# A change to a kernel

A Trainium2 kernel in Tile. Each change is traced through the code before it is run; then its result is given, and at the end why.

## The inputs

From the reference program:

~~~python
D_MODEL = 1024
BATCH = 1
SEQ = 2048
DEPTH = 2
N_MIXERS = 3
BLOCK = 128
NORM_EPS = 1e-6
SB_HEADS = 16
SB_HEAD_DIM = 64
SB_WIDTH = SB_HEADS * SB_HEAD_DIM
MLA_HEADS = 8
MLA_NOPE_DIM = 128
MLA_ROPE_DIM = 64
MLA_QK_DIM = MLA_NOPE_DIM + MLA_ROPE_DIM
MLA_V_DIM = 128
MLA_Q_RANK = 256
MLA_KV_RANK = 128
MLA_WIDTH = MLA_HEADS * MLA_V_DIM
ROPE_THETA = 10000.0
SWA_HEADS = 16
SWA_KV_HEADS = 4
SWA_GROUP = SWA_HEADS // SWA_KV_HEADS
SWA_HEAD_DIM = 64
SWA_WINDOW = 128
SWA_WIDTH = SWA_HEADS * SWA_HEAD_DIM
kernel_name = 'hybrid_sb_mla_swa_gated_trunk'
_drawn_inputs = setup_inputs
def setup_inputs(seed: int = 0) -> dict:
    key = jax.random.key(seed)
    ks = jax.random.split(key, 24)
    sb_in = 4 * SB_WIDTH
    mla_in = MLA_Q_RANK + MLA_KV_RANK + MLA_ROPE_DIM + MLA_WIDTH
    swa_in = SWA_WIDTH + 2 * SWA_KV_HEADS * SWA_HEAD_DIM + SWA_WIDTH
    return {
        'x': jax.random.normal(ks[0], (BATCH, SEQ, D_MODEL), jnp.float32),
        'l0_norm': _gain(ks[1], D_MODEL),
        'l0_w_in': _dense(ks[2], D_MODEL, sb_in),
        'l0_w_out': _dense(ks[3], SB_WIDTH, D_MODEL),
        'l1_norm': _gain(ks[4], D_MODEL),
        'l1_w_in': _dense(ks[5], D_MODEL, mla_in),
        'l1_q_a_norm': _gain(ks[6], MLA_Q_RANK),
        'l1_w_uq': _dense(ks[7], MLA_Q_RANK, MLA_HEADS * MLA_QK_DIM),
        'l1_kv_a_norm': _gain(ks[8], MLA_KV_RANK),
        'l1_w_ukv': _dense(ks[9], MLA_KV_RANK, MLA_HEADS * (MLA_NOPE_DIM + MLA_V_DIM)),
        'l1_q_head_norm': _gain(ks[10], MLA_QK_DIM),
        'l1_k_head_norm': _gain(ks[11], MLA_QK_DIM),
        'l1_w_out': _dense(ks[12], MLA_WIDTH, D_MODEL),
        'l2_norm': _gain(ks[13], D_MODEL),
        'l2_w_in': _dense(ks[14], D_MODEL, swa_in),
        'l2_q_head_norm': _gain(ks[15], SWA_HEAD_DIM),
        'l2_k_head_norm': _gain(ks[16], SWA_HEAD_DIM),
        'l2_sinks': 0.5 * jax.random.normal(ks[17], (SWA_HEADS,), jnp.float32),
        'l2_w_out': _dense(ks[18], SWA_WIDTH, D_MODEL),
        'l3_norm': _gain(ks[19], D_MODEL),
        'l3_w_in': _dense(ks[20], D_MODEL, sb_in),
        'l3_w_out': _dense(ks[21], SB_WIDTH, D_MODEL),
    }
def setup_inputs(seed=0):
    import zlib
    import numpy as np
    out = dict(_drawn_inputs(seed))
    spreads = {}
    factors = {'l0_norm': 4.636,
     'l1_norm': 8.0,
     'l1_q_a_norm': 8.0,
     'l1_kv_a_norm': 8.0,
     'l1_q_head_norm': 8.0,
     'l1_k_head_norm': 8.0}
    for name, (base, spread) in spreads.items():
        noise = np.random.default_rng([zlib.crc32(name.encode()), seed]).standard_normal(out[name].shape)
        drawn = base * np.exp(spread * noise) if base else spread * noise
        out[name] = __import__('jax').numpy.asarray(drawn.astype(out[name].dtype))
    for name, factor in factors.items():
        out[name] = (out[name] * factor).astype(out[name].dtype)
    return out
~~~

## The kernel

This version passes the check below.

~~~python
import math
from contextlib import ExitStack, contextmanager
import numpy as np
import concourse.bass as bass
import concourse.tile as tile
from concourse import mybir
from concourse._compat import with_exitstack
from concourse.masks import make_identity
F32 = mybir.dt.float32
F32R = mybir.dt.float32r
BF16 = mybir.dt.bfloat16
AF = mybir.ActivationFunctionType
ALU = mybir.AluOpType
AX = mybir.AxisListType
PSUM = bass.MemoryType.PSUM
DRAM = bass.MemoryType.DRAM
P = 128
D = 1024
KD = D // P
EPS = 1e-6
NEG = -1.0e30
G = 512
HP0 = 8
H1 = 8
QK1 = 192
class Ref:
    def __init__(self, buf, box, chain=()):
        self.buf, self.box, self.chain = buf, box, chain
    def _with(self, f):
        return Ref(self.buf, self.box, self.chain + (f,))
    def __getitem__(self, idx):
        return self._with(lambda a: a[idx])
    def bitcast(self, dt):
        return self._with(lambda a: a.bitcast(dt))
    def rearrange(self, *args, **kw):
        return self._with(lambda a: a.rearrange(*args, **kw))
    def unsqueeze(self, n):
        return self._with(lambda a: a.unsqueeze(n))
    def broadcast_to(self, shape):
        return self._with(lambda a: a.broadcast_to(shape))
    def resolve(self):
        a = self.buf.tile
        for f in self.chain:
            a = f(a)
        return a
class Buf:
    def __init__(self, shape, ring=None, make=None, tile=None):
        self.shape, self.ring, self.make, self.tile = shape, ring, make, tile
        self.writes, self.reads = [], []
        self.left, self.end = 0, 0.0
    def __getitem__(self, idx):
        idx = idx if isinstance(idx, tuple) else (idx,)
        box = []
        for d, n in enumerate(self.shape):
            i = idx[d] if d < len(idx) else slice(None)
            box.append((i, i + 1) if isinstance(i, int) else i.indices(n)[:2])
        return Ref(self, box, (lambda a: a[idx],))
    def all(self):
        return Ref(self, [(0, n) for n in self.shape])
class Pool:
    def __init__(self, open_, after=(), below=()):
        self.open_, self.after, self.below = open_, after, below
        self.rings, self.left, self.end, self.guard, self.pool = {}, 0, 0.0, None, None
    def tile(self, shape, dt, tag, bufs=1, spare=None):
        if tag not in self.rings:
            self.rings[tag] = Ring(self, bufs, spare)
        ring = self.rings[tag]
        b = Buf(shape, ring, lambda: self.pool.tile(shape, dt, tag=tag, name=tag, bufs=ring.bufs))
        ring.queue.append(b)
        return b
    def ready(self):
        return self.pool is not None or all(p.left == 0 for p in self.after)
    def start(self):
        return max([p.end for p in self.after], default=0.0) if self.pool is None else 0.0
    def enter(self):
        if self.pool is None:
            for p in self.below:
                p.enter()
            for p in self.after:
                if p.guard is not None:
                    p.guard.__exit__(None, None, None)
                    p.guard = None
            self.guard = self.open_()
            self.pool = self.guard.__enter__()
class Ring:
    def __init__(self, pool, bufs, spare):
        self.pool, self.bufs, self.spare = pool, bufs, spare
        self.queue, self.at, self.free = [], 0, [0.0] * bufs
class Op:
    __slots__ = ("eng", "dur", "calls", "deps", "succ", "prio", "ready", "bufs", "idx", "lat")
class Sched:
    LAT = {"pe": 120.0, "act": 120.0, "dve": 180.0, "pool": 150.0, "sp": 2000.0}
    WINDOW = 6000
    def __init__(self):
        self.ops, self.cur, self.pools = [], None, []
    def pool(self, open_, after=(), below=()):
        p = Pool(open_, after, below)
        self.pools.append(p)
        return p
    def add(self, eng, dur, call, outs, ins):
        op = self.cur
        if not isinstance(op, Op):
            op = Op()
            op.eng, op.dur, op.calls, op.deps, op.succ, op.bufs = eng, 0.0, [], set(), [], []
            op.idx = op.prio = len(self.ops)
            op.ready = 0.0
            op.lat = self.LAT[eng]
            self.ops.append(op)
            if self.cur is not None:
                self.cur = op
        op.dur += dur
        op.calls.append(call)
        for refs, write in ((ins, False), (outs, True)):
            for r in refs:
                b = r.buf
                hit = lambda box: all(x0 < y1 and y0 < x1 for (x0, x1), (y0, y1) in zip(box, r.box))
                for box, o in b.writes:
                    if o is not op and hit(box):
                        op.deps.add(o)
                if write:
                    for box, o in b.reads:
                        if o is not op and hit(box):
                            op.deps.add(o)
                if b.ring is not None and b not in op.bufs:
                    op.bufs.append(b)
                    b.left += 1
                    b.ring.pool.left += 1
                (b.writes if write else b.reads).append((r.box, op))
        return op
    @contextmanager
    def group(self):
        self.cur = False
        yield
        self.cur = None
    def spread(self, a, b, lo, hi):
        for i in range(a, b):
            self.ops[i].prio = lo + (i - a + 0.5) / max(b - a, 1) * (hi - lo)
    def issue(self):
        ops = self.ops
        count = {}
        for op in ops:
            count[op] = len(op.deps)
            for d in op.deps:
                d.succ.append(op)
        free = {e: 0.0 for e in self.LAT}
        bus = 0.0
        avail = {e: [] for e in self.LAT}
        held = [op for op in ops if not count[op]]
        done, first, seen = set(), 0, 0
        held.reverse()
        later = []
        while first < len(ops):
            limit = first + self.WINDOW
            while held and held[-1].idx < limit:
                op = held.pop()
                avail[op.eng].append(op)
            if later:
                rest = []
                for op in later:
                    if op.idx < limit:
                        avail[op.eng].append(op)
                    else:
                        rest.append(op)
                later = rest
            best = None
            for e, ready in avail.items():
                pick = None
                for op in ready:
                    t = max(free[e], op.ready)
                    ok = True
                    new = [b for b in op.bufs if b.tile is None]
                    for b in new:
                        r = b.ring
                        m = sum(c.ring is r for c in new)
                        head = any(b is c for c in r.queue[r.at:r.at + m])
                        need = m if head or r.spare is None else m + r.spare
                        if not ((head or r.spare is not None) and len(r.free) >= need and r.pool.ready()):
                            ok = False
                            break
                        t = max(t, sorted(r.free)[m - 1], r.pool.start())
                    if not ok:
                        continue
                    key = (max(t, free[e] + 30.0), op.prio)
                    if pick is None or key < pick[0]:
                        pick = (key, t, op)
                if pick is not None and (best is None or pick[1] < best[1]):
                    best = pick
            if best is None:
                raise RuntimeError("no instruction can be issued")
            _, t, op = best
            avail[op.eng].remove(op)
            for b in op.bufs:
                if b.tile is not None:
                    continue
                r = b.ring
                r.free.remove(min(r.free))
                r.pool.enter()
                b.tile = b.make()
                while r.at < len(r.queue) and r.queue[r.at].tile is not None:
                    r.at += 1
            for c in op.calls:
                c()
            if op.eng == "sp":
                bus = max(bus, t) + op.dur
                free["sp"] = max(t + 475.0, bus - 2000.0)
                end = bus
            else:
                end = free[op.eng] = t + op.dur
            fin = end + op.lat
            for b in op.bufs:
                b.left -= 1
                b.end = max(b.end, fin)
                b.ring.pool.left -= 1
                b.ring.pool.end = max(b.ring.pool.end, t)
                if b.left == 0:
                    b.ring.free.append(b.end)
            for s in op.succ:
                count[s] -= 1
                s.ready = max(s.ready, fin)
                if not count[s]:
                    later.append(s)
            done.add(op)
            while first < len(ops) and ops[first] in done:
                first += 1
        for p in reversed(self.pools):
            if p.guard is not None:
                p.guard.__exit__(None, None, None)
                p.guard = None
def R(x):
    if isinstance(x, Buf):
        return x.tile
    return x.resolve() if isinstance(x, Ref) else x
def refs(*xs):
    return [x.all() if isinstance(x, Buf) else x for x in xs if isinstance(x, (Buf, Ref))]
class Chip:
    def __init__(self, nc, sched):
        self.nc, self.s = nc, sched
        self.eng = {"dve": nc.vector, "pool": nc.gpsimd}
    def mm(self, out, l, r, start, stop, n=G):
        self.s.add("pe", max(n / 2.4, 107.0) + 3.0,
                   lambda: self.nc.tensor.matmul(R(out), lhsT=R(l), rhs=R(r), start=start, stop=stop),
                   refs(out), refs(l, r))
    def turn(self, out, src, ident):
        self.s.add("pe", 109.0, lambda: self.nc.tensor.transpose(R(out), R(src), R(ident)), refs(out), refs(src, ident))
    def act(self, out, src, func, n=G, bias=None, scale=None, accum=None):
        def call():
            kw = {}
            if bias is not None:
                kw["bias"] = R(bias)
            if scale is not None:
                kw["scale"] = R(scale)
            if accum is not None:
                kw["accum_out"] = R(accum)
            self.nc.scalar.activation(R(out), R(src), func, **kw)
        extra = len(refs(bias, scale)) + (accum is not None)
        self.s.add("act", 60.0 + 0.833 * n + 93.0 * extra, call, refs(out, accum), refs(src, bias, scale))
    def tt(self, eng, out, a, b, op, n=G):
        ns = 70.0 + 1.045 * n if eng == "dve" else 155.0 + 2.1 * n
        self.s.add(eng, ns, lambda: self.eng[eng].tensor_tensor(out=R(out), in0=R(a), in1=R(b), op=op),
                   refs(out), refs(a, b))
    def pow(self, out, a, b, n):
        self.s.add("pool", 300.0 + 165.0 * n,
                   lambda: self.nc.gpsimd.tensor_tensor(out=R(out), in0=R(a), in1=R(b), op=ALU.pow),
                   refs(out), refs(a, b))
    def ts(self, eng, out, a, s1, s2, op0=ALU.mult, op1=ALU.mult, n=G):
        ns = 60.0 + 0.6 * n if eng == "dve" else 90.0 + 1.3 * n
        self.s.add(eng, ns, lambda: self.eng[eng].tensor_scalar(out=R(out), in0=R(a), scalar1=R(s1), scalar2=R(s2),
                                                                op0=op0, op1=op1),
                   refs(out), refs(a, s1, s2))
    def stt(self, out, a, s, b, op0, op1, n=G, accum=None):
        def call():
            kw = {} if accum is None else {"accum_out": R(accum)}
            self.nc.vector.scalar_tensor_tensor(out=R(out), in0=R(a), scalar=R(s), in1=R(b), op0=op0, op1=op1, **kw)
        self.s.add("dve", 130.0 + 1.045 * n, call, refs(out, accum), refs(a, s, b))
    def scan(self, out, a, b, init, n=G):
        self.s.add("dve", 90.0 + 2.1 * n,
                   lambda: self.nc.vector.tensor_tensor_scan(R(out), R(a), R(b), initial=R(init), op0=ALU.mult,
                                                             op1=ALU.bypass),
                   refs(out), refs(a, b, init))
    def reduce(self, out, src, op, n=G, negate=False):
        kw = {"negate": True} if negate else {}
        self.s.add("dve", 75.0 + 1.03 * n,
                   lambda: self.nc.vector.tensor_reduce(out=R(out), in_=R(src), axis=AX.X, op=op, **kw),
                   refs(out), refs(src))
    def recip(self, out, src):
        self.s.add("dve", 80.0, lambda: self.nc.vector.reciprocal(R(out), R(src)), refs(out), refs(src))
    def copy(self, eng, out, src, n=G):
        ns = 70.0 + 1.045 * n if eng == "dve" else 120.0 + 3.3 * n
        self.s.add(eng, ns, lambda: self.eng[eng].tensor_copy(R(out), R(src)), refs(out), refs(src))
    def fill(self, out, v):
        self.s.add("pool", 40.0, lambda: self.nc.gpsimd.memset(R(out), v), refs(out), [])
    def dma(self, out, src, kb):
        self.s.add("sp", kb * 1024 / 360.0 + 100.0, lambda: self.nc.sync.dma_start(out=R(out), in_=R(src)),
                   refs(out), refs(src))
HLS = ((0, 0), (0, 1), (1, 0))
@with_exitstack
def trunk(ctx: ExitStack, tc: tile.TileContext, x, w0, wo0, g0, g1, wlat, wgate, gqa, gkva,
          wuq, wukv, gqn, gkn, gqp, gkp, cosd, sins, wo1, out):
    nc = tc.nc
    S = x.shape[0]
    NT = S // P
    NG = S // G
    ctx.enter_context(tc.manual_schedule())
    sched = Sched()
    C = Chip(nc, sched)
    def sb(name, side="left", after=(), below=()):
        return sched.pool(lambda: tc.tile_pool(name=name, bufs=1, side=side, reuse_waits="tile"), after, below)
    const = sb("const")
    ps = sched.pool(lambda: tc.tile_pool(name="ps", bufs=1, space=PSUM))
    dram = ctx.enter_context(tc.tile_pool(name="dram", bufs=1, space=DRAM))
    def scratch(shape, name):
        return Buf(shape, tile=dram.tile(shape, F32, name=name))
    def bank(tag):
        bufs, spare = {"z": (3, None), "t": (2, 1), "av": (1, None), "pj": (2, 1)}[tag]
        return ps.tile([P, G], F32, tag, bufs, spare)
    xn_d = scratch([NG, KD, P, 2, G], "xn_d")
    y_d = scratch([NG, P, HP0, 2, G], "y_d")
    x1_d = scratch([NT, P, D], "x1_d")
    g1_d = scratch([NG, 8, P, G], "g1_d")
    c_d = scratch([NG, P, 3, 2, G], "c_d")
    y1_d = scratch([NG, P, H1, 2, G], "y1_d")
    ident = const.tile([P, P], F32, "ident")
    identb = const.tile([P, P], BF16, "identb")
    sched.add("pool", 1000.0, lambda: make_identity(nc, R(ident)), refs(ident), [])
    C.copy("dve", identb, ident, P)
    mtmp = const.tile([P, P], F32, "mtmp")
    masks = []
    for m, base in enumerate((-1, 0)):
        mask = const.tile([P, P], BF16, f"mask{m}")
        C.fill(mtmp, 0.0)
        sched.add("pool", 300.0,
                  lambda base=base: nc.gpsimd.affine_select(out=R(mtmp), in_=R(mtmp), compare_op=ALU.is_ge, fill=NEG,
                                                            base=base, pattern=[[-1, P]], channel_multiplier=1),
                  refs(mtmp), refs(mtmp))
        C.copy("dve", mask, mtmp, P)
        masks.append(mask)
    half = const.tile([P, 8], F32, "half")
    C.fill(half, -0.5)
    gsb0 = const.tile([P, KD], F32, "gsb0")
    gsb1 = const.tile([P, KD], F32, "gsb1")
    def split(hi, lo, src, n=G, gain=None):
        C.act(hi, src, AF.Copy, n, scale=gain)
        if gain is None:
            C.tt("dve", lo, src, hi.bitcast(F32), ALU.subtract, n)
        else:
            C.stt(lo, src, gain, hi.bitcast(F32), ALU.mult, ALU.subtract, n)
    def split_sb(hi, lo, src, n, eng="pool"):
        C.act(hi, src, AF.Copy, n)
        C.tt(eng, lo, src, hi.bitcast(F32), ALU.subtract, n)
    def rstd(pl, ss, n, dim, name):
        v = pl.tile([P, n], F32, name + "v", 2)
        C.ts("pool", v, ss, 1.0 / dim, EPS, ALU.mult, ALU.add, n)
        r = pl.tile([P, n], F32, name + "r", 2)
        C.pow(r, v, half[:, :n], n)
        return r
    def norm_scale(pl, xts, jtag, jbufs, mixed=False):
        for i in range(4):
            ss = pl.tile([P, 1], F32, "nss", 4)
            junk = pl.tile([P, D], BF16, jtag, jbufs)
            if mixed and i % 2:
                C.stt(junk, xts[i], 1.0, xts[i], ALU.mult, ALU.mult, D, accum=ss)
            else:
                C.act(junk, xts[i], AF.Square, D, accum=ss)
            r = rstd(pl, ss, 1, D, "n")
            if mixed and i % 2:
                C.ts("dve", xts[i], xts[i], r, 1.0, n=D)
            elif mixed:
                C.act(xts[i], xts[i], AF.Copy, D, scale=r)
            else:
                C.ts("pool", xts[i], xts[i], r, 1.0, n=D)
    def norm_turn(xts, gain, dst, j, tag):
        for k in range(KD):
            tb = bank(tag)
            with sched.group():
                for i in range(4):
                    C.turn(tb[:, i * P:(i + 1) * P], xts[i][:, k * P:(k + 1) * P], ident)
            t = dst(k)
            split(t[:, 0, :], t[:, 1, :], tb, gain=gain[:, k:k + 1])
            C.dma(xn_d[j, k], t.all().bitcast(F32), 512)
    def unit(acc, w, xk, n=G, after=None):
        for k in range(KD):
            with sched.group():
                for m, (a, b) in enumerate(HLS):
                    C.mm(acc, w(a, k), xk(k, b), k == 0 and m == 0, k == KD - 1 and m == 2, n)
            if after:
                after(k)
    pw = sb("pw", "right")
    pk = sb("pk", below=(const,))
    pa = sb("pa", below=(pk,))
    XB = KD + 2
    ws, kv, xq, cur = {}, {}, {}, {}
    def load_w(hp, u):
        w = pw.tile([P, 2, KD, P], F32R, "w", 4)
        for k in range(0, KD, 2):
            raw = pw.tile([P, 2, P], F32, "wraw", 4)
            C.dma(raw, w0[hp, u, :, k:k + 2, :], 128)
            split_sb(w[:, 0, k:k + 2], w[:, 1, k:k + 2], raw, 2 * P)
        ws[hp, u] = w
    def xn_tile():
        return pw.tile([P, 2, G], F32R, "xn", XB)
    def load_xn(hp, j, k):
        t = xn_tile()
        C.dma(t.all().bitcast(F32), xn_d[j, k], 512)
        xq[hp, j, k] = t
    def load_x(j):
        if j < 2:
            xt = pa.tile([P, 4, D], F32, "at", 2)
            xts = [xt[:, i, :] for i in range(4)]
        else:
            xts = [pk.tile([P, D], F32, ("ks", "vv")[i % 2], 5).all() for i in range(4)]
        for i in range(4):
            C.dma(xts[i], x[(4 * j + i) * P:(4 * j + i + 1) * P, :], 512)
        return xts
    def xn_dst(j):
        def dst(k):
            xq[0, j, k] = xn_tile()
            return xq[0, j, k]
        return dst
    stages = [(hp, j) for hp in range(HP0) for j in range(NG)]
    def proj0(n):
        hp, j = stages[n]
        nxt = stages[n + 1] if n + 1 < len(stages) else None
        def mul(u, after=None):
            acc = bank("pj")
            w = ws[hp, u]
            unit(acc, lambda a, k: w[:, a, k, :], lambda k, b: xq[hp, j, k][:, b, :], after=after)
            if j == NG - 1 and hp + 1 < HP0:
                load_w(hp + 1, u)
            return acc
        acc = mul(0)
        qd = pk.tile([P, 2, 2, G], F32R, "qd", 2)
        for h in range(2):
            lo_, hi_ = slice(64 * h, 64 * h + 64), slice(64 - 64 * h, 128 - 64 * h)
            split(qd[lo_, h, 0, :], qd[lo_, h, 1, :], acc[lo_, :])
            C.dma(qd[hi_, h].bitcast(F32), qd[lo_, h].bitcast(F32), 256)
        acc = mul(1)
        ks = pk.tile([P, 2, G], F32R, "ks", 5)
        for h in range(2):
            lo_, hi_ = slice(64 * h, 64 * h + 64), slice(64 - 64 * h, 128 - 64 * h)
            split(ks[lo_, h, :], ks[hi_, h, :], acc[lo_, :])
        acc = mul(2)
        vt = pa.tile([P, G], F32, "tmp", 2)
        C.act(vt, acc, AF.Copy)
        tb = bank("pj")
        with sched.group():
            for c in range(4):
                C.turn(tb[:, c * P:(c + 1) * P], vt[:, c * P:(c + 1) * P], ident)
        vv = pk.tile([P, 4, 4, 64], F32R, "vv", 5)
        tv = tb.all().rearrange("p (c h d) -> p c h d", c=4, h=2)
        split(vv[:, :, 0::3, :], vv[:, :, 1:3, :], tv)
        def ahead(k):
            if nxt and nxt[0] > 0:
                if k == 0:
                    for e in range(XB - KD):
                        load_xn(*nxt, e)
                if k + XB - KD < KD:
                    load_xn(*nxt, k + XB - KD)
        acc = mul(3, ahead)
        sg = pa.tile([P, G], F32, "tmp", 2)
        C.act(sg, acc, AF.Sigmoid)
        gt = pa.tile([P, G], F32, "gt", 2)
        C.tt("dve", gt, acc, sg, ALU.mult)
        kv[hp, j] = (ks, vv)
        cur[hp, j] = (qd, gt)
    def attn0(hp, j):
        qd, gt = cur[hp, j]
        y = pa.tile([P, G], F32, "y")
        for h in range(2):
            av = bank("av")
            prev = {}
            for g in range(j, -1, -1):
                ks, vv = kv[hp, g]
                diag = g == j
                at = pa.tile([P, 2, 4, G], F32R, "at", 2)
                for rt in range(4):
                    W = (rt + 1) * P if diag else G
                    z = bank("z")
                    with sched.group():
                        for l in range(2):
                            C.mm(z[:, :W], qd[:, h, l, rt * P:(rt + 1) * P], ks[:, h, :W], l == 0,
                                 l == 1 and not diag, W)
                        if diag:
                            C.mm(z[:, W - P:W], identb, masks[0], False, True, P)
                    a = pa.tile([P, G], F32, "a", 5)
                    C.act(a[:, :W], z[:, :W], AF.Sigmoid, W, scale=0.125)
                    C.act(z[:, :W], z[:, :W], AF.Sigmoid, W, scale=-0.125)
                    pp = pa.tile([P, G + 8], F32, "pp", 3)
                    C.scan(pp[:, 0:W][:, ::-1], z[:, 0:W][:, ::-1], a[:, 0:W][:, ::-1], 1.0 if diag else prev[rt].all(), W)
                    if diag:
                        C.fill(pp[:, W:W + 1], 1.0)
                    else:
                        C.copy("pool", pp[:, W:W + 1], prev[rt], 1)
                    C.tt("pool", a[:, :W], a[:, :W], pp[:, 1:W + 1], ALU.mult, W)
                    if g > 0:
                        prev[rt] = pa.tile([P, 1], F32, "cy", 8)
                        C.copy("pool", prev[rt], pp[:, 0:1], 1)
                    tb = bank("t")
                    n = W // P
                    with sched.group():
                        for c in range(n):
                            C.turn(tb[:, c * P:(c + 1) * P], a[:, c * P:(c + 1) * P], ident)
                    tv = tb[:, :W].rearrange("p (c t) -> p c t", t=P)
                    split(at[:, 0, 0:n, rt * P:(rt + 1) * P], at[:, 1, 0:n, rt * P:(rt + 1) * P], tv, W)
                for c in range(4):
                    t0 = c * P if diag else 0
                    with sched.group():
                        for l in range(2):
                            C.mm(av[:, t0:G], vv[:, c, 2 * h:2 * h + 2, :], at[:, l, c, t0:G],
                                 diag and c == 0 and l == 0, g == 0 and c == 3 and l == 1, G - t0)
            a_, b_ = slice(64 * h, 64 * h + 64), slice(64 - 64 * h, 128 - 64 * h)
            C.act(y[a_, :], av[b_, :], AF.Copy)
            C.tt("dve", y[a_, :], av[a_, :], y[a_, :], ALU.add)
        yh = pa.tile([P, 2, G], F32R, "yh")
        C.tt("dve", y, y, gt, ALU.mult)
        split_sb(yh[:, 0, :], yh[:, 1, :], y, G)
        C.dma(y_d[j, :, hp], yh.all().bitcast(F32), 512)
    x0 = load_x(0)
    load_w(0, 0)
    C.dma(gsb0, g0, 4)
    C.dma(gsb1, g1, 4)
    norm_scale(pa, x0, "tmp", 2, True)
    norm_turn(x0, gsb0, xn_dst(0), 0, "pj")
    load_w(0, 1)
    nextx = load_x(1) if NG > 1 else None
    for u in range(2, 4):
        load_w(0, u)
    if NG > 1:
        norm_scale(pa, nextx, "tmp", 2)
    proj0(0)
    pm = sb("pm", "right", (pw,))
    wo = {}
    def load_wo(pl, src, k0, k1, praw=None):
        for k in range(k0, k1):
            wo[k] = pl.tile([P, 2, D], F32R, "wo", k1 - k0)
            for n in range(2):
                raw = (praw or pl).tile([P, G], F32, "woraw", 2)
                cs = slice(n * G, (n + 1) * G)
                C.dma(raw, src[:, k, cs], 256)
                split_sb(wo[k][:, 0, cs], wo[k][:, 1, cs], raw, G, "dve" if n else "pool")
    def load_y(pl, yd, j, k, tag, bufs):
        t = pl.tile([P, 2, G], F32R, tag, bufs)
        C.dma(t.all().bitcast(F32), yd[j, :, k], 512)
        return t
    yts = {}
    for n, (hp, j) in enumerate(stages):
        a0 = len(sched.ops)
        attn0(hp, j)
        a1 = len(sched.ops)
        if n + 1 < len(stages):
            if hp == 0 and j + 1 < NG:
                norm_turn(nextx, gsb0, xn_dst(j + 1), j + 1, "pj")
            proj0(n + 1)
            if hp == 0 and j + 2 < NG:
                nextx = load_x(j + 2)
                norm_scale(pa, nextx, "tmp", 2)
        else:
            load_wo(pm, wo0, 0, 6)
            for k in range(KD):
                yts[0, k] = load_y(pm, y_d, 0, k, "y", KD)
        sched.spread(a1, len(sched.ops), a0, a1)
    def out_proj(i, yt, xt, after=None):
        acc = [bank("pj" if i % 2 == 0 else "z") for _ in range(2)]
        for k in range(KD):
            with sched.group():
                for a, b in HLS:
                    for n in range(2):
                        w = wo[k][b][n] if isinstance(wo[k], list) else wo[k][:, b, n * G:(n + 1) * G]
                        C.mm(acc[n], yt[k][:, a, i * P:(i + 1) * P], w,
                             k == 0 and a == 0 and b == 0, k == KD - 1 and a == 1)
            if after:
                after(k)
        for n in range(2):
            cs = slice(n * G, (n + 1) * G)
            C.tt("dve", xt[:, cs], acc[n], xt[:, cs], ALU.add)
    def rope(pl, src, c_, s_, n, name):
        t1 = pl.tile([P, n, 64], F32, name + "1", 2)
        t2 = pl.tile([P, n, 64], F32, name + "2", 2)
        C.tt("pool", t1, src, c_, ALU.mult, n * 64)
        for o in range(2):
            C.tt("pool", t2[:, :, 32 * o:32 * o + 32], src[:, :, 32 - 32 * o:64 - 32 * o],
                 s_[:, :, 32 * o:32 * o + 32], ALU.mult, n * 32)
        return t1, t2
    keep = sb("keep", after=(pa, pk))
    kper = keep.tile([P, NT, 64], F32, "kper")
    kss = keep.tile([P, NT], F32, "kss")
    cq = keep.tile([P, NT, 64], F32, "cq")
    sq = keep.tile([P, NT, 64], F32, "sq")
    gq_n = keep.tile([P, 1], F32, "gq_n")
    gk_n = keep.tile([P, 1], F32, "gk_n")
    gqk = keep.tile([P, 1], F32, "gqk")
    pb = sb("pb", after=(pa, pk), below=(keep,))
    pl = sb("pl", after=(pa, pk), below=(pb,))
    load_wo(pl, wo0, 6, KD, pm)
    wl = pb.tile([P, 2, KD, 448], F32R, "wl")
    gl = pb.tile([P, 3], F32, "gl")
    ck = pb.tile([P, NT, 64], F32, "ck")
    sk = pb.tile([P, NT, 64], F32, "sk")
    def prep():
        C.dma(gq_n, gqn, 1)
        C.dma(gk_n, gkn, 1)
        C.tt("dve", gqk, gq_n, gk_n, ALU.mult, 1)
        C.dma(gl[:, 0:2], gqa, 1)
        C.dma(gl[:, 2:3], gkva, 1)
        for k in range(KD):
            for n in range(2):
                raw = pl.tile([P, 224], F32, "wlraw", 2)
                cs = slice(224 * n, 224 * n + 224)
                C.dma(raw, wlat[:, k, cs], 112)
                split_sb(wl[:, 0, k, cs], wl[:, 1, k, cs], raw, 224)
    def prep_rope():
        for c_, s_, gp in ((cq, sq, gqp), (ck, sk, gkp)):
            gb = pb.tile([P, 1, 64], F32, "gb", 2)
            C.dma(gb[:, 0, :], gp[0:1, :].broadcast_to([P, 64]), 32)
            C.dma(c_, cosd, 512)
            C.dma(s_, sins, 512)
            C.tt("dve", c_, c_, gb.all().broadcast_to([P, NT, 64]), ALU.mult, NT * 64)
            for o in range(2):
                C.tt("dve", s_[:, :, 32 * o:32 * o + 32], s_[:, :, 32 * o:32 * o + 32],
                     gb[:, :, 32 - 32 * o:64 - 32 * o].broadcast_to([P, NT, 32]), ALU.mult, NT * 32)
    for j in range(NG):
        done = []
        for i in range(4):
            xt = pl.tile([P, D], F32, "xr", 6)
            t = 4 * j + i
            C.dma(xt, x[t * P:(t + 1) * P, :], 512)
            def ahead(k):
                if i == 3 and j + 1 < NG:
                    yts[j + 1, k] = load_y(pm, y_d, j + 1, k, "y", KD)
            out_proj(i, [yts[j, k] for k in range(KD)], xt, ahead)
            C.dma(x1_d[t], xt, 512)
            done.append(xt)
        norm_scale(pl, done, "junk", 1)
        norm_turn(done, gsb1, lambda k: pl.tile([P, 2, G], F32R, "xn1", 4), j, "t")
        if j == 0:
            prep()
        if j == min(1, NG - 1):
            prep_rope()
    pl2 = sb("pl2", "right", (pm,))
    pg = sb("pg", after=(pl,), below=(pb,))
    KB = KD + 2
    xk = {}
    def xkload(j, k):
        xk[j, k] = pb.tile([P, 2, G], F32R, "xk0", 3) if j == 0 and k < 3 else pl2.tile([P, 2, G], F32R, "xk", KB)
        C.dma(xk[j, k].all().bitcast(F32), xn_d[j, k], 512)
    for k in range(KD):
        xkload(0, k)
    wgs = []
    def load_wg():
        for u in range(8):
            w = pg.tile([P, 2, KD, P], F32R, "wgs", 7) if u else pl2.tile([P, 2, KD, P], F32R, "wgs0")
            for n in range(2):
                raw = pl2.tile([P, 4, P], F32, "wgraw", 3)
                ks_ = slice(4 * n, 4 * n + 4)
                C.dma(raw, wgate[u, :, ks_], 256)
                split_sb(w[:, 0, ks_], w[:, 1, ks_], raw, 4 * P, "dve" if n else "pool")
            wgs.append(w)
    for j in range(NG):
        ls = pl2.tile([P, 4, 448], F32, "ls")
        ss8 = pl2.tile([P, 2, 4], F32, "ss8", 2)
        for i in range(4):
            acc = bank("z")
            unit(acc[:, :448], lambda a, k: xk[j, k][:, a, i * P:(i + 1) * P], lambda k, b: wl[:, b, k, :], 448)
            C.act(ls[:, i, :], acc[:, :448], AF.Copy, 448)
            j1 = pl2.tile([P, 256], BF16, "j1", 2)
            C.act(j1, acc[:, 0:256], AF.Square, 256, accum=ss8[:, 0, i:i + 1])
            C.act(j1[:, 0:128], acc[:, 256:384], AF.Square, 128, accum=ss8[:, 1, i:i + 1])
            C.act(j1[:, 0:64], acc[:, 384:448], AF.Square, 64, accum=kss[:, 4 * j + i:4 * j + i + 1])
        C.ts("pool", ss8[:, 1, :], ss8[:, 1, :], 2.0, 0.0, ALU.mult, ALU.add, 4)
        r8 = rstd(pl2, ss8.all().rearrange("p a b -> p (a b)"), 8, 256, "l")
        t1, t2 = rope(pl2, ls[:, :, 384:448], ck[:, 4 * j:4 * j + 4, :], sk[:, 4 * j:4 * j + 4, :], 4, "rk")
        C.tt("pool", kper[:, 4 * j:4 * j + 4, :], t1, t2, ALU.add, 256)
        for i in range(4):
            for n, (c0, c1) in enumerate(((0, 256), (256, 384))):
                C.ts("pool", ls[:, i, c0:c1], ls[:, i, c0:c1], r8[:, 4 * n + i:4 * n + i + 1], 1.0, n=c1 - c0)
        if j == 0:
            load_wg()
        ct = pl2.tile([P, 3, 2, G], F32R, "ct")
        for m in range(3):
            tb = bank("t")
            with sched.group():
                for i in range(4):
                    C.turn(tb[:, i * P:(i + 1) * P], ls[:, i, m * P:(m + 1) * P], ident)
            split(ct[:, m, 0, :], ct[:, m, 1, :], tb, gain=gl[:, m:m + 1])
        C.dma(c_d[j], ct.all().bitcast(F32), 1536)
        for u in range(8):
            acc = bank("pj")
            def ahead(k):
                if u == 7 and j + 1 < NG:
                    xkload(j + 1, k)
            unit(acc, lambda a, k: wgs[u][:, a, k, :], lambda k, b: xk[j, k][:, b, :], after=ahead)
            sg = pl2.tile([P, G], F32, "sg", 2)
            C.act(sg, acc, AF.Sigmoid)
            C.tt("dve", sg, acc, sg, ALU.mult)
            C.dma(g1_d[j, u], sg, 256)
    ISQ = 1.0 / math.sqrt(QK1)
    SB = 22
    pw1 = sb("pw1", "right", (pl2,))
    pa1 = sb("pa1", after=(pg, pb))
    pk1 = sb("pk1", after=(pg, pb), below=(pa1,))
    wh, kv1, cur1 = {}, {}, {}
    stages = [(h, j) for h in range(H1) for j in range(NG)]
    def load_wh(h):
        rq_ = pw1.tile([P, 2, QK1], F32, "wuqr")
        C.dma(rq_, wuq[h], 192)
        wq = pw1.tile([P, 2, 2, QK1], F32R, "wuq", 2)
        split_sb(wq[:, 0], wq[:, 1], rq_, 384)
        rk_ = pw1.tile([P, 256], F32, "wukvr")
        C.dma(rk_, wukv[h], 128)
        wkv = pw1.tile([P, 2, 256], F32R, "wukv", 2)
        split_sb(wkv[:, 0], wkv[:, 1], rk_, 256)
        wh[h] = (wq, wkv)
    def proj1(n):
        h, j = stages[n]
        if j == 0:
            load_wh(h)
        wq, wkv = wh[h]
        c = pw1.tile([P, 3, 2, G], F32R, "c", 2)
        C.dma(c.all().bitcast(F32), c_d[j], 1536)
        qs = pa1.tile([P, 4, QK1], F32, "qs")
        kn = pa1.tile([P, 4, P], F32, "kn")
        ss8 = pa1.tile([P, 2, 4], F32, "s8", 2)
        vv = pk1.tile([P, 4, 2, P], F32R, "vv1", 6)
        for i in range(4):
            acc = bank("pj")
            t = slice(i * P, (i + 1) * P)
            with sched.group():
                for n_, (m, (a, b)) in enumerate([(m, ab) for m in range(2) for ab in HLS]):
                    C.mm(acc[:, 0:QK1], c[:, m, a, t], wq[:, b, m, :], n_ == 0, n_ == 5, QK1)
            with sched.group():
                for n_, (a, b) in enumerate(HLS):
                    C.mm(acc[:, QK1:448], c[:, 2, a, t], wkv[:, b, :], n_ == 0, n_ == 2, 256)
            j1 = pa1.tile([P, QK1], BF16, "j1", 2)
            C.act(j1, acc[:, 0:QK1], AF.Square, QK1, accum=ss8[:, 0, i:i + 1])
            C.act(j1[:, 0:P], acc[:, QK1:QK1 + P], AF.Square, P, accum=ss8[:, 1, i:i + 1])
            C.act(qs[:, i, :], acc[:, 0:QK1], AF.Copy, QK1)
            C.copy("dve", kn[:, i, :], acc[:, QK1:QK1 + P], P)
            split(vv[:, i, 0, :], vv[:, i, 1, :], acc[:, QK1 + P:448], P)
        C.tt("pool", ss8[:, 1, :], ss8[:, 1, :], kss[:, 4 * j:4 * j + 4], ALU.add, 4)
        r8 = rstd(pa1, ss8.all().rearrange("p a b -> p (a b)"), 8, QK1, "a")
        for i in range(4):
            C.ts("dve", qs[:, i, :], qs[:, i, :], r8[:, i:i + 1], ISQ, n=QK1)
        for i in range(4):
            C.ts("dve", kn[:, i, :], kn[:, i, :], r8[:, 4 + i:5 + i], 1.0, n=P)
        js = slice(4 * j, 4 * j + 4)
        t1, t2 = rope(pa1, qs[:, :, P:QK1], cq[:, js, :], sq[:, js, :], 4, "rq")
        qp = pa1.tile([P, 4, 2, 64], F32, "qp")
        kp = pa1.tile([P, 4, 2, 64], F32, "kp")
        for d in range(2):
            C.tt("pool", qp[:, :, d, :], t1, t2, ALU.add, 256)
        for d in range(2):
            C.tt("pool", kp[:, :, d, :], kper[:, js, :],
                 r8[:, 4:8].unsqueeze(2).broadcast_to([P, 4, 64]), ALU.mult, 256)
        qn = pk1.tile([P, 2, G], F32R, "qn", 2)
        qpt = pk1.tile([P, 2, G], F32R, "qpt", 2)
        knt = pk1.tile([P, 2, G], F32R, "knt", 5)
        kpt = pk1.tile([P, G], F32R, "kpt", 5)
        def tr(f):
            tb = bank("pj")
            with sched.group():
                for i in range(4):
                    C.turn(tb[:, i * P:(i + 1) * P], f(i), ident)
            return tb
        tb = tr(lambda i: qs[:, i, 0:P])
        split(qn[:, 0, :], qn[:, 1, :], tb)
        tb = tr(lambda i: kn[:, i, :])
        split(knt[:, 0, :], knt[:, 1, :], tb, gain=gqk)
        tb = tr(lambda i: qp[:, i].rearrange("p a b -> p (a b)"))
        split(qpt[:, 0, :], qpt[:, 1, :], tb)
        tb = tr(lambda i: kp[:, i].rearrange("p a b -> p (a b)"))
        C.act(kpt, tb, AF.Copy)
        C.tt("dve", kpt[64:128, :], tb[64:128, :], kpt[64:128, :].bitcast(F32), ALU.subtract)
        kv1[h, j] = (knt, kpt, vv)
        cur1[h, j] = (qn, qpt)
    def attn1(h, j):
        qn, qpt = cur1[h, j]
        st = {}
        for rt in range(4):
            t = slice(rt * P, (rt + 1) * P)
            nm = pa1.tile([P, 4], F32, "nm", 3)
            sm = pa1.tile([P, 4], F32, "sm", 3)
            for g in range(j + 1):
                knt, kpt, _ = kv1[h, g]
                diag = g == j
                W = (rt + 1) * P if diag else G
                z = bank("z")
                with sched.group():
                    C.mm(z[:, :W], qn[:, 0, t], knt[:, 0, :W], True, False, W)
                    C.mm(z[:, :W], qn[:, 0, t], knt[:, 1, :W], False, False, W)
                    C.mm(z[:, :W], qn[:, 1, t], knt[:, 0, :W], False, False, W)
                    C.mm(z[:, :W], qpt[:, 0, t], kpt[:, :W], False, False, W)
                    C.mm(z[:, :W], qpt[:, 1, t], kpt[:, :W], False, not diag, W)
                    if diag:
                        C.mm(z[:, W - P:W], identb, masks[1], False, True, P)
                C.reduce(nm[:, g:g + 1], z[:, :W], ALU.max, W, negate=True)
                s = pa1.tile([P, G], F32, "s", SB)
                C.act(s[:, :W], z[:, :W], AF.Exp, W, bias=nm[:, g:g + 1], accum=sm[:, g:g + 1])
                st[rt, g] = (s, W)
            ri = pa1.tile([P, 2], F32, "ri", 3)
            if j:
                c = pa1.tile([P, 4], F32, "c4", 3)
                C.reduce(ri[:, 0:1], nm[:, :j + 1], ALU.min, 4)
                C.act(c[:, :j + 1], nm[:, :j + 1], AF.Exp, 4, bias=ri[:, 0:1], scale=-1.0)
                C.stt(sm[:, :j + 1], c[:, :j + 1], 1.0, sm[:, :j + 1], ALU.mult, ALU.mult, 4, accum=ri[:, 0:1])
                C.recip(ri[:, 1:2], ri[:, 0:1])
            else:
                C.recip(ri[:, 1:2], sm[:, 0:1])
            for g in range(j + 1):
                s, W = st[rt, g]
                C.ts("pool", s[:, :W], s[:, :W], c[:, g:g + 1] if j else 1.0, ri[:, 1:2], n=W)
        g1t = pa1.tile([P, G], F32, "g1t", 2)
        C.dma(g1t, g1_d[j, h], 256)
        av = bank("av")
        for g in range(j + 1):
            vv = kv1[h, g][2]
            for c in range(4):
                r0 = c if g == j else 0
                t0 = r0 * P
                tb = bank("t")
                with sched.group():
                    for rt in range(r0, 4):
                        C.turn(tb[:, rt * P:(rt + 1) * P], st[rt, g][0][:, c * P:(c + 1) * P], ident)
                pt = pa1.tile([P, 2, G], F32R, "pt", 4)
                split(pt[:, 0, t0:G], pt[:, 1, t0:G], tb[:, t0:G], G - t0)
                with sched.group():
                    for n, (a, b) in enumerate(HLS):
                        C.mm(av[:, t0:G], vv[:, c, a, :], pt[:, b, t0:G], g == 0 and c == 0 and n == 0,
                             g == j and c == 3 and n == 2, G - t0)
        y = pa1.tile([P, G], F32, "y1")
        C.tt("dve", y, av, g1t, ALU.mult)
        yh = pa1.tile([P, 2, G], F32R, "yh1")
        split_sb(yh[:, 0, :], yh[:, 1, :], y, G)
        C.dma(y1_d[j, :, h], yh.all().bitcast(F32), 512)
    proj1(0)
    for n, (h, j) in enumerate(stages):
        if n + 1 < len(stages):
            proj1(n + 1)
        attn1(h, j)
    pf = sb("pf", "right", (pw1,))
    pfo = sb("pfo", after=(pk1,))
    yts = {}
    load_wo(pf, wo1, 0, 4)
    for k in range(4):
        yts[0, k] = load_y(pa1, y1_d, 0, k, "pt", 4)
    for k in range(4, KD):
        part = [[pa1.tile([P, G], F32R, "s", SB) for _ in range(2)] for _ in range(2)]
        for n in range(2):
            raw = pf.tile([P, G], F32, "woraw", 2)
            C.dma(raw, wo1[:, k, n * G:(n + 1) * G], 256)
            split_sb(part[0][n].all(), part[1][n].all(), raw, G, "dve" if n else "pool")
        wo[k] = part
    for k in range(4, KD):
        yts[0, k] = load_y(pfo, y1_d, 0, k, "y", 12)
    for j in range(NG):
        for i in range(4):
            t = 4 * j + i
            xt = pfo.tile([P, D], F32, "xr", 5)
            C.dma(xt, x1_d[t], 512)
            def ahead(k):
                if i == 1 and j + 1 < NG:
                    yts[j + 1, k] = load_y(pfo, y1_d, j + 1, k, "y", 12)
            out_proj(i, [yts[j, k] for k in range(KD)], xt, ahead)
            C.dma(out[t * P:(t + 1) * P, :], xt, 512)
    sched.issue()
def _arrays(inputs):
    a = {k: np.asarray(v) for k, v in inputs.items()}
    c = np.ascontiguousarray
    x = a["x"][0]
    S = x.shape[0]
    w0 = c(a["l0_w_in"].reshape(KD, P, 4, HP0, P).transpose(3, 2, 1, 0, 4))
    w1 = a["l1_w_in"].reshape(KD, P, 1472)
    half = 32
    inv = (np.float32(10000.0) ** (-np.arange(half, dtype=np.float32) / np.float32(half))).astype(np.float32)
    ang = np.arange(S, dtype=np.float32)[:, None] * inv[None, :]
    co, si = np.cos(ang), np.sin(ang)
    cosd = np.concatenate([co, co], axis=1).reshape(S // P, P, 64).transpose(1, 0, 2)
    sins = np.concatenate([-si, si], axis=1).reshape(S // P, P, 64).transpose(1, 0, 2)
    gq, gk = a["l1_q_head_norm"], a["l1_k_head_norm"]
    return {
        "x": c(x),
        "w0": w0,
        "wo0": c(a["l0_w_out"].reshape(KD, P, D).transpose(1, 0, 2)),
        "g0": c(a["l0_norm"].reshape(KD, P).T),
        "g1": c(a["l1_norm"].reshape(KD, P).T),
        "wlat": c(w1[:, :, :448].transpose(1, 0, 2)),
        "wgate": c(w1[:, :, 448:].reshape(KD, P, 8, P).transpose(2, 1, 0, 3)),
        "gqa": c(a["l1_q_a_norm"].reshape(2, P).T),
        "gkva": c(a["l1_kv_a_norm"].reshape(1, P).T),
        "wuq": c(a["l1_w_uq"].reshape(2, P, H1, QK1).transpose(2, 1, 0, 3)),
        "wukv": c(a["l1_w_ukv"].reshape(P, H1, 256).transpose(1, 0, 2)),
        "gqn": c(gq[:P].reshape(P, 1)),
        "gkn": c(gk[:P].reshape(P, 1)),
        "gqp": c(gq[P:].reshape(1, 64)),
        "gkp": c(gk[P:].reshape(1, 64)),
        "cosd": c(cosd.astype(np.float32)),
        "sins": c(sins.astype(np.float32)),
        "wo1": c(a["l1_w_out"].reshape(KD, P, D).transpose(1, 0, 2)),
    }
def kernel(**inputs):
    import concourse.bacc as _bacc
    from concourse.bass_utils import run_bass_kernel_spmd as _run
    nc = _bacc.Bacc("TRN2", target_bir_lowering=False, num_devices=1)
    arrays, args = {}, []
    for name, arr in _arrays(inputs).items():
        key = f"in_{name}_dram"
        arrays[key] = arr
        args.append(nc.dram_tensor(key, arr.shape, mybir.dt.from_np(arr.dtype), kind="ExternalInput").ap())
    S = arrays["in_x_dram"].shape[0]
    args.append(nc.dram_tensor("out_0_dram", (S, D), F32, kind="ExternalOutput").ap())
    with tile.TileContext(nc) as tc:
        trunk(tc, *args)
    r = _run(nc, [arrays], core_ids=[0])
    return r.results[0]["out_0_dram"].reshape(1, S, D)
~~~

## The check

Each version is built for the chip and then run in the instruction-level simulator with its race detector on. The run must end, and the outputs must be finite and agree with the reference within bounds. A version can fail by a data race, a semaphore race, a deadlock, NaN or inf, wrong values, a read of memory that it has not written, or a refusal by the build. The simulator fills memory that was never written with NaN and refuses most reads of bytes that still belong to an earlier tile. Tile gives a tile its slot at its first write; tiles of one tag take their slots in the order in which the code first writes them, while other ready work may be reordered; a deadlock over slots is found when the kernel is built.

## Change 1, to the kernel above

~~~diff
--- before.py
+++ after.py
@@ -637,10 +637,12 @@
             prep_rope()
     pl2 = sb("pl2", "right", (pm,))
     pg = sb("pg", after=(pl,), below=(pb,))
-    KB = KD + 2
     xk = {}
     def xkload(j, k):
-        xk[j, k] = pb.tile([P, 2, G], F32R, "xk0", 3) if j == 0 and k < 3 else pl2.tile([P, 2, G], F32R, "xk", KB)
+        if k < 3:
+            xk[j, k] = pb.tile([P, 2, G], F32R, "xk0", 3)
+        else:
+            xk[j, k] = (pg if j % 2 else pl2).tile([P, 2, G], F32R, "xk", KD - 3)
         C.dma(xk[j, k].all().bitcast(F32), xn_d[j, k], 512)
     for k in range(KD):
         xkload(0, k)
@@ -685,56 +687,86 @@
         for u in range(8):
             acc = bank("pj")
             def ahead(k):
-                if u == 7 and j + 1 < NG:
+                if j + 1 < NG and (u == 7 or u == 0) and (k < 3) == (u == 7):
                     xkload(j + 1, k)
             unit(acc, lambda a, k: wgs[u][:, a, k, :], lambda k, b: xk[j, k][:, b, :], after=ahead)
-            sg = pl2.tile([P, G], F32, "sg", 2)
+            sg = pg.tile([P, G], F32, "sg", 2)
             C.act(sg, acc, AF.Sigmoid)
             C.tt("dve", sg, acc, sg, ALU.mult)
             C.dma(g1_d[j, u], sg, 256)
     ISQ = 1.0 / math.sqrt(QK1)
     SB = 22
+    CKV = 1
     pw1 = sb("pw1", "right", (pl2,))
     pa1 = sb("pa1", after=(pg, pb))
     pk1 = sb("pk1", after=(pg, pb), below=(pa1,))
     wh, kv1, cur1 = {}, {}, {}
     stages = [(h, j) for h in range(H1) for j in range(NG)]
     def load_wh(h):
-        rq_ = pw1.tile([P, 2, QK1], F32, "wuqr")
-        C.dma(rq_, wuq[h], 192)
-        wq = pw1.tile([P, 2, 2, QK1], F32R, "wuq", 2)
-        split_sb(wq[:, 0], wq[:, 1], rq_, 384)
-        rk_ = pw1.tile([P, 256], F32, "wukvr")
-        C.dma(rk_, wukv[h], 128)
+        if h % 2 == 0:
+            wq = pw1.tile([P, 2, 2, 2 * QK1], F32R, "wuq")
+            for e in range(2):
+                raw = pw1.tile([P, 2, QK1], F32, "wuqr")
+                C.dma(raw, wuq[h + e], 192)
+                es = slice(e * QK1, (e + 1) * QK1)
+                split_sb(wq[:, 0, :, es], wq[:, 1, :, es], raw, 384)
+            wh["q"] = wq
+        raw = pw1.tile([P, 256], F32, "wukvr")
+        C.dma(raw, wukv[h], 128)
         wkv = pw1.tile([P, 2, 256], F32R, "wukv", 2)
-        split_sb(wkv[:, 0], wkv[:, 1], rk_, 256)
-        wh[h] = (wq, wkv)
+        split_sb(wkv[:, 0], wkv[:, 1], raw, 256)
+        wh["kv"] = wkv
+    def load_c(n):
+        h, j = stages[n]
+        if h % 2 == 0:
+            cqt = pw1.tile([P, 2, 2, G], F32R, "cqt")
+            C.dma(cqt.all().bitcast(F32), c_d[j, :, 0:2], 1024)
+            wh["cq"] = cqt
+        ckv = pw1.tile([P, 2, G], F32R, "ckv", CKV)
+        C.dma(ckv.all().bitcast(F32), c_d[j, :, 2], 512)
+        wh["ckv"] = ckv
+    qs1 = {}
     def proj1(n):
         h, j = stages[n]
         if j == 0:
             load_wh(h)
-        wq, wkv = wh[h]
-        c = pw1.tile([P, 3, 2, G], F32R, "c", 2)
-        C.dma(c.all().bitcast(F32), c_d[j], 1536)
-        qs = pa1.tile([P, 4, QK1], F32, "qs")
+        load_c(n)
+        wq, wkv = wh["q"], wh["kv"]
+        if h % 2 == 0:
+            for e in range(2):
+                qs1[h + e, j] = (pw1.tile([P, 4, QK1], F32, f"qs{e}", 1 + 3 * e),
+                                 pa1.tile([P, 2, 4], F32, f"s8{e}", 2 + 3 * e))
+        qs, ss8 = qs1[h, j]
         kn = pa1.tile([P, 4, P], F32, "kn")
-        ss8 = pa1.tile([P, 2, 4], F32, "s8", 2)
         vv = pk1.tile([P, 4, 2, P], F32R, "vv1", 6)
-        for i in range(4):
+        ckv = wh["ckv"]
+        for i2 in range(0, 4, 2):
             acc = bank("pj")
-            t = slice(i * P, (i + 1) * P)
-            with sched.group():
-                for n_, (m, (a, b)) in enumerate([(m, ab) for m in range(2) for ab in HLS]):
-                    C.mm(acc[:, 0:QK1], c[:, m, a, t], wq[:, b, m, :], n_ == 0, n_ == 5, QK1)
-            with sched.group():
-                for n_, (a, b) in enumerate(HLS):
-                    C.mm(acc[:, QK1:448], c[:, 2, a, t], wkv[:, b, :], n_ == 0, n_ == 2, 256)
-            j1 = pa1.tile([P, QK1], BF16, "j1", 2)
-            C.act(j1, acc[:, 0:QK1], AF.Square, QK1, accum=ss8[:, 0, i:i + 1])
-            C.act(j1[:, 0:P], acc[:, QK1:QK1 + P], AF.Square, P, accum=ss8[:, 1, i:i + 1])
-            C.act(qs[:, i, :], acc[:, 0:QK1], AF.Copy, QK1)
-            C.copy("dve", kn[:, i, :], acc[:, QK1:QK1 + P], P)
-            split(vv[:, i, 0, :], vv[:, i, 1, :], acc[:, QK1 + P:448], P)
+            for i in range(i2, i2 + 2):
+                t = slice(i * P, (i + 1) * P)
+                o = 256 * (i - i2)
+                with sched.group():
+                    for n_, (a, b) in enumerate(HLS):
+                        C.mm(acc[:, o:o + 256], ckv[:, a, t], wkv[:, b, :], n_ == 0, n_ == 2, 256)
+                j1 = pa1.tile([P, QK1], BF16, "j1", 2)
+                C.act(j1[:, 0:P], acc[:, o:o + P], AF.Square, P, accum=ss8[:, 1, i:i + 1])
+            av_ = acc.all().rearrange("p (i e d) -> p i e d", i=2, e=2)
+            C.copy("dve", kn[:, i2:i2 + 2, :], av_[:, :, 0, :], 256)
+            split(vv[:, i2:i2 + 2, 0, :], vv[:, i2:i2 + 2, 1, :], av_[:, :, 1, :], 256)
+        if h % 2 == 0:
+            cqt = wh["cq"]
+            for i in range(4):
+                acc = bank("pj")
+                t = slice(i * P, (i + 1) * P)
+                with sched.group():
+                    for n_, (m, (a, b)) in enumerate([(m, ab) for m in range(2) for ab in HLS]):
+                        C.mm(acc[:, 0:2 * QK1], cqt[:, m, a, t], wq[:, b, m, :], n_ == 0, n_ == 5, 2 * QK1)
+                for e in range(2):
+                    es = slice(e * QK1, (e + 1) * QK1)
+                    qe, se = qs1[h + e, j]
+                    j1 = pa1.tile([P, QK1], BF16, "j1", 2)
+                    C.act(j1, acc[:, es], AF.Square, QK1, accum=se[:, 0, i:i + 1])
+                    C.act(qe[:, i, :], acc[:, es], AF.Copy, QK1)
         C.tt("pool", ss8[:, 1, :], ss8[:, 1, :], kss[:, 4 * j:4 * j + 4], ALU.add, 4)
         r8 = rstd(pa1, ss8.all().rearrange("p a b -> p (a b)"), 8, QK1, "a")
         for i in range(4):
~~~

### Trace

1. Hunks in order.
 - `xkload`: k<3 now always uses pb tag "xk0" (3 slots). Other k use tag "xk" with 5 slots, in pl2 for even j and in pg for odd j. `KB` is removed.
 - `ahead` in the gate loop: loads for j+1 are split between u==0 (k≥3) and u==7 (k<3). "sg" moves from pl2 to pg.
 - `load_wh`: one "wuq" tile [P,2,2,384] per head pair, with "wukv" still per head.
 - `load_c`: "cqt" [P,2,2,G] for even heads, "ckv" [P,2,G] for every head, one slot each.
 - `proj1`: tags "qs0" (1 slot), "qs1" (4), "s80" (2), "s81" (5). Two kv blocks share one "pj" bank, and the q product is 384 columns wide for two heads.

2. Is every `xk[j,k]` loaded exactly once and before use? For j=0, `xkload(0, k)` runs for all k. For j+1, `(k < 3) == (u == 7)` gives k=3..7 at u=0 and k=0..2 at u=7. Each k therefore appears once, all before the latent loop of j+1 is added. At j=3, `j + 1 < NG` stops it. `KB` has no other reader; `XB` is a separate name.

3. Can the slots block? xk0: at j=0, u=7, `after(k)` follows the group that reads xk[0,k], and u=7 is its last reader, so the slot frees there. "xk": j=1 takes five pg slots and j=2 takes five pl2 slots at j=1, u=0, when j=0's readers are all earlier in the program. j=3 takes pg slots at j=2, u=0, after j=1's last reader. No load waits on a later reader.

4. Does pg exist when j=1's loads want it? pg opens after pl is drained, and the "wgs" tiles already need that. `load_wg()` precedes the u loop of j=0, so nothing in pl depends on these loads.

5. Moving "sg" lets pl2 drain before pg, so pw1 may open while pg and pb are open. Left then: const 1888, keep 12448, pb 49696, pg 57344+20480+4096 = 81920, total 145952. pl2: xk 20480, wgs0 8192, wgraw 6144, ls 7168, small tiles 192, j1 1024, rk 4096, ct 12288, total 59584. Together that is 205536 against about 208 KiB = 212992; 24576 bytes merely moved from right to left. pw1 is smaller than pl2, so its early opening also fits.

6. Space in the layer-1 phase. pw1: wuq 6144, wuqr 1536, wukvr 1024, wukv 4096, cqt 8192, ckv 4096, qs0 3072, qs1 12288 = 40448. pa1: kn 2048, s80 and s81 224, j1 768, av and ar 128, rq 4096, qp and kp 4096, nm/sm/ri/c4 384, s 45056, g1t 4096, pt 16384, y1 2048, yh1 4096 = 83424. pk1: 24576+8192+8192+20480+10240 = 71680. const plus keep: 14336. The sum is 209888, leaving about 2,900 bytes. The earlier layout by the same count is 209728: pw1 gains 3072, pa1 loses 3072 for qs and gains 160 for s81. It fits.

7. Does opening pw1 early deadlock over "pj" banks? A kv product of `proj1(0)` could take a bank while the gates still run, and its reader needs "j1" in pa1, which waits for pg. The ring is `"pj": (2, 1)`: a non-head tile needs `m + r.spare` = 2 free, so it leaves one bank for the head. The head gate unit takes that bank, its "sg" readers release it, and the next one follows. pg drains and pa1 opens. That closes the question.

8. Do the single-slot rings stall? ckv of stage n+1 waits for stage n's kv groups, which come earlier. cqt is rewritten only at even h, after the previous stage's q groups. wuq for h=2 waits for h=0, j=3. The two "wuqr" raws at e=0 and e=1 use one slot, and the first frees after its `split_sb`. qs1: four tiles from (0,0..3) are consumed at (1,0..3). The tile for (2,0) needs (1,0) released, and that belongs to an earlier stage. s81 holds five.

9. Names and shapes. `wh["q"]` set at h=0 is still the pair's weight for j=1..3, and odd h does not use it. `wq[:, 0, :, es]` is [P,2,192], matching raw. `c_d[j, :, 0:2]` is [P,2,2,G] and `c_d[j, :, 2]` is [P,2,G], matching the tiles. `wq[:, b, m, :]` is 384 wide and `acc[:, 0:2 * QK1]` is 1536 bytes, within one 2 KiB bank. `qs1[h + e, j]` at h=6 reaches 7, the last head.

10. Two kv groups in one bank: at i2=0, the group at columns 0:256 starts and ends, then 256:512 starts. Could the second start flag damage the first? Each group is three matmuls issued inside one `sched.group()`, so they never interleave. By the Trainium skill's PSUM page a start clears has_written bits over the bank, not data, so a finished first block survives. The six-step q group has its own bank and one start.

11. May ScalarE's Square read of columns 0:128 overlap TensorE writing 256:512? The skill's PSUM page makes that a collision by bank and quadrant. The two boxes are disjoint for `Sched`, so it adds no edge, but both are accesses of one tile, and Tile serializes same-bank pairs of two engines within a tensor. The DVE copy and ScalarE split of `av_` are covered likewise.

12. Operands. `av_[:, :, 0, :]` is [P,2,128] against `kn[:, i2:i2 + 2, :]`, same shape. `split` gives DVE one PSUM input and one SBUF input, which is legal. Pool's `split_sb` touches SBUF only. All new partition ranges start at 0.

13. Is ss8 complete before `rstd`? For even h, row 0 comes from `se[:, 0, i]` for i=0..3 and row 1 from the kv Squares. For odd h, row 0 of s81 was written by the even head at the same j, and row 1 now. The first consumer, the Pool add of kss, comes after both loops. qs of the odd head is filled by four Copies and scaled only in its own stage. Nothing is unwritten when read.

14. Forecast: no fault found. The riskiest new access is the kv pair sharing a bank with two starts, closed by the grouped, completed triples and Tile's same-bank serialization. Next is early pw1 use, closed by the spare "pj" bank; then the margin of about 2,900 bytes, which shrank by only 160. The version is expected to pass.

Verdict before the run: it passes the check (chance of passing: 88 in 100).

### Result

The version passed the check.

## Why change 1 passed

A near version read memory that it had not written, or went out of bounds:

~~~text
RuntimeError: Attempt to read data for sbuf tensor s81_22235 (id: 2926) accessed memory that's potentially conflicting with
  - wl_19146 (line 68, id: 2628)
~~~

From that version to this one:

~~~diff
--- before.py
+++ after.py
@@ -764,8 +764,8 @@
                 for e in range(2):
                     es = slice(e * QK1, (e + 1) * QK1)
-                    qs, ss8 = qs1[h + e, j]
+                    qe, se = qs1[h + e, j]
                     j1 = pa1.tile([P, QK1], BF16, "j1", 2)
-                    C.act(j1, acc[:, es], AF.Square, QK1, accum=ss8[:, 0, i:i + 1])
-                    C.act(qs[:, i, :], acc[:, es], AF.Copy, QK1)
+                    C.act(j1, acc[:, es], AF.Square, QK1, accum=se[:, 0, i:i + 1])
+                    C.act(qe[:, i, :], acc[:, es], AF.Copy, QK1)
         C.tt("pool", ss8[:, 1, :], ss8[:, 1, :], kss[:, 4 * j:4 * j + 4], ALU.add, 4)
         r8 = rstd(pa1, ss8.all().rearrange("p a b -> p (a b)"), 8, QK1, "a")
~~~

At an even head, `proj1` handles two heads' tiles. `qs, ss8 = qs1[h, j]` names the stage's own pair, and the q loop then also visits the odd head's pair. After that loop, `C.tt("pool", ss8[:, 1, :], ss8[:, 1, :], kss[...], ...)` must still mean the own tile.

`qe, se = qs1[h + e, j]` keeps it so. At h=0, `ss8` stays s80: row 1 comes from the kv Squares and row 0 from the e=0 Squares. s81 gets only row 0 then; its row 1 is written by the kv Squares of head 1 at the same j, before that stage's Pool add.

The near version rebound `qs, ss8` in the loop, so after e=1 the even stage held s81. The kv Squares had already filled row 1 of s80, so the add read row 1 of s81, which nothing had written. The message names a read of `s81_22235` in bytes potentially conflicting with `wl_19146`, a tile of pb, and pa1 opens only after pb. The reading instruction is not named; likely it is that Pool add. Its `qs` would also have been head 1's (not run further).

The deciding rule comes from the code: Python rebinding outlives the loop. The message shows the checker refusing bytes that still belong to an earlier tile.

The trace in hindsight. The forecast was right. Step 13 decided it: it sends row 0 to `se[:, 0, i]` and takes row 1 of s81 from the odd head's own stage, and so closes the unwritten read. It does not say that the separate names `qe, se` are what keep `ss8` on s80 through the even stage, and step 14 lists bank sharing, the early pw1 and the margin as the risks without naming it. The recount gives 205536 and 209888 bytes, leaving about 2,900 of about 212,800. The result settles the slot and space doubts of steps 3 to 8 for the build and the simulator. It leaves the bank sharing of step 11 unproved on the chip.

To carry over. When a stage starts producing tiles for two heads inside a loop, check which tile each name still holds after the loop, and that every row read through it was written by then.
